# A change to a kernel

A Trainium2 kernel in Tile. Each change is traced through the code before it is run; then its result is given, and at the end why.

## The inputs

From the reference program:

~~~python
D_MODEL = 1024
BATCH = 1
SEQ = 1024
DEPTH = 2
DEC_BATCH = 8
DEC_SEQ = 8
PAST_LEN = 512
PAGE_SIZE = 128
N_META = 16
N_A_LAYERS = DEPTH // 2
N_B_LAYERS = DEPTH - N_A_LAYERS
H_A = 8
DK_A = D_MODEL // (2 * H_A)
DV_A = D_MODEL // H_A
CHUNK_A = 64
GATE_CAP = 15.0
H_B = 16
DH_B = D_MODEL // H_B
Q_BLOCK = 128
D_FF = -(-8 * D_MODEL // (3 * 256)) * 256
EPS = 1e-6
kernel_name = 'fox_mlstm_yoco_step'
_drawn_inputs = setup_inputs
def setup_inputs(seed: int = 0) -> dict:
    key = jax.random.key(seed)
    ks = jax.random.split(key, 32)
    f32 = jnp.float32
    n_pages = PAST_LEN // PAGE_SIZE
    n_phys = (DEC_BATCH * n_pages * 5) // 4
    HK, HV, HD = H_A * DK_A, H_A * DV_A, H_B * DH_B
    def nrm(k, shape, scale=1.0):
        return jax.random.normal(k, shape, f32) * scale
    def gain(k, shape):
        return 1.0 + 0.05 * jax.random.normal(k, shape, f32)
    page_table = jax.random.permutation(ks[8], n_phys)[:DEC_BATCH * n_pages].reshape(DEC_BATCH, n_pages).astype(jnp.int32)
    return {
        'x_prompt': nrm(ks[0], (BATCH, SEQ, D_MODEL)),
        'x_sample': nrm(ks[1], (DEC_BATCH, DEC_SEQ, D_MODEL)),
        'state_C': nrm(ks[2], (N_A_LAYERS, DEC_BATCH, H_A, DK_A, DV_A), 0.5),
        'state_n': nrm(ks[3], (N_A_LAYERS, DEC_BATCH, H_A, DK_A), 0.5),
        'state_m': nrm(ks[4], (N_A_LAYERS, DEC_BATCH, H_A)),
        'cache_k': nrm(ks[5], (n_phys, PAGE_SIZE, H_B, DH_B)),
        'cache_v': nrm(ks[6], (n_phys, PAGE_SIZE, H_B, DH_B)),
        'cache_logf': jax.nn.log_sigmoid(3.0 + nrm(ks[7], (n_phys, PAGE_SIZE, H_B))),
        'page_table': page_table,
        'meta_tokens': nrm(ks[9], (N_META, D_MODEL)),
        'norm_a': gain(ks[10], (N_A_LAYERS, D_MODEL)),
        'w_in_a': nrm(ks[11], (N_A_LAYERS, D_MODEL, 2 * HK + 2 * HV + 2 * H_A), D_MODEL ** -0.5),
        'b_ig_a': nrm(ks[12], (N_A_LAYERS, H_A), 0.5),
        'b_fg_a': 3.0 + nrm(ks[13], (N_A_LAYERS, H_A), 0.5),
        'mh_norm_a': gain(ks[14], (N_A_LAYERS, H_A, DV_A)),
        'w_out_a': nrm(ks[15], (N_A_LAYERS, HV, D_MODEL), HV ** -0.5),
        'norm_kv': gain(ks[16], (D_MODEL,)),
        'w_kvf': nrm(ks[17], (D_MODEL, 2 * HD + H_B), D_MODEL ** -0.5),
        'b_fg_b': 3.0 + nrm(ks[18], (H_B,), 0.5),
        'k_norm_b': gain(ks[19], (DH_B,)),
        'norm_b': gain(ks[20], (N_B_LAYERS, D_MODEL)),
        'w_qo_b': nrm(ks[21], (N_B_LAYERS, D_MODEL, HD + D_MODEL), D_MODEL ** -0.5),
        'q_norm_b': gain(ks[22], (N_B_LAYERS, DH_B)),
        'w_out_b': nrm(ks[23], (N_B_LAYERS, HD, D_MODEL), HD ** -0.5),
        'norm_ffn': gain(ks[24], (DEPTH, D_MODEL)),
        'w_gate_up': nrm(ks[25], (DEPTH, D_MODEL, 2 * D_FF), D_MODEL ** -0.5),
        'w_down': nrm(ks[26], (DEPTH, D_FF, D_MODEL), D_FF ** -0.5),
        'norm_final': gain(ks[27], (D_MODEL,)),
    }
def setup_inputs(seed=0):
    import zlib
    import numpy as np
    out = dict(_drawn_inputs(seed))
    spreads = {}
    factors = {'cache_logf': 2.945, 'norm_b': 8.0, 'q_norm_b': 8.0}
    for name, (base, spread) in spreads.items():
        noise = np.random.default_rng([zlib.crc32(name.encode()), seed]).standard_normal(out[name].shape)
        drawn = base * np.exp(spread * noise) if base else spread * noise
        out[name] = __import__('jax').numpy.asarray(drawn.astype(out[name].dtype))
    for name, factor in factors.items():
        out[name] = (out[name] * factor).astype(out[name].dtype)
    return out
~~~

## The kernel

This version passes the check below. Parts that the changes do not touch are left out, as marked.

~~~python
from contextlib import ExitStack
import concourse.bass as bass
import concourse.tile as tile
from concourse import mybir
from concourse.masks import make_identity
F32 = mybir.dt.float32
F32R = mybir.dt.float32r
I32 = mybir.dt.int32
AF = mybir.ActivationFunctionType
ALU = mybir.AluOpType
AX = mybir.AxisListType
PSUM = bass.MemoryType.PSUM
DRAM = bass.MemoryType.DRAM
P = 128
D = 1024
KT = D // P
NB, NQ = 8, 8
NS = NB * NQ
NM = 16
SEQ = 1024
T0 = NS + NM
T = T0 + SEQ
NP = NM + SEQ
TT = [(0, T0)] + [(T0 + P * i, T0 + P * (i + 1)) for i in range(SEQ // P)]
NT = len(TT)
GRP = [(0, 1, 2), (3, 4, 5), (6, 7, 8)]
TS = [(TT[g[0]][0], TT[g[-1]][1]) for g in GRP]
SL = max(b - a for a, b in TS)
HA, DK, DV = 8, 64, 128
HB, DH = 16, 64
DFF = 2816
NF = DFF // P
PAGE, NPG = 128, 4
PAST = PAGE * NPG
EPS = 1e-6
CAP = 15.0
# ... lines 37 to 42 stand in the diff
        self.n = 0
    def pool(self, name, bufs=1, **kw):
        if kw.get("space") is not DRAM:
            kw.setdefault("reuse_waits", "tile")
        return self.tc.tile_pool(name=name, bufs=bufs, **kw)
    def uid(self, s):
        self.n += 1
        return f"{s}_{self.n}"
    def mm3(self, ps, sh, sl, mh, ml, first, last):
        mm = self.nc.tensor.matmul
        mm(ps, sh, mh, start=first, stop=False)
        mm(ps, sh, ml, start=False, stop=False)
        mm(ps, sl, mh, start=False, stop=last)
    def consts(self):
        nc, I = self.nc, self.I
        c = self.ctx.enter_context(self.pool("const"))
        self.dram = self.ctx.enter_context(self.tc.tile_pool(name="scr", bufs=1, space=DRAM))
# ... lines 60 to 62 left out
        self.ones = c.tile([P, P], F32, name="ones")
        nc.vector.memset(self.ones, 1.0)
        self.eps = c.tile([P, 1], F32, name="eps")
        nc.vector.memset(self.eps, EPS)
        self.gain = c.tile([P, NG], F32, name="gain")
# ... lines 68 to 70 left out
        with self.pool("g0") as gp, self.pool("g0p", space=PSUM) as pp:
            rows = gp.tile([NG, P], F32, name="grows")
            for at, src, n in (
                (G_A, I["norm_a"][0], 8), (G_F, I["norm_ffn"].rearrange("l d -> (l d)"), 16),
                (G_KV, I["norm_kv"], 8), (G_B, I["norm_b"][0], 8), (G_FIN, I["norm_final"], 8),
                (G_MH, I["mh_norm_a"][0].rearrange("h d -> (h d)"), 8),
            ):
                nc.scalar.dma_start(rows[at : at + n, :], src.rearrange("(k p) -> k p", p=P))
            ps = pp.tile([P, NG], F32, name="gps")
            nc.tensor.transpose(ps, rows, self.ident[:NG, :NG])
            nc.vector.tensor_copy(self.gain, ps)
    def wpools(self, ctx, raw, split, **side):
        self.wp = ctx.enter_context(self.pool(self.uid("wpool"), **(side or {"side": "right"})))
        self.wbufs = (raw, split)
    def load_w(self, pieces, g=None, nk=KT, keep=None):
        nc = self.nc
        n = sum(p.shape[1] for p in pieces)
        new = lambda pool, nm, dt, bufs: pool.tile([P, max(nk * n, self.wmin)], dt, name=self.uid(nm), tag=nm, bufs=bufs)[
            :, : nk * n].rearrange("p (k n) -> p k n", k=nk)
        if self.slots:
            x = self.slot
            cut = lambda t: t[:, : nk * n].rearrange("p (k n) -> p k n", k=nk)
            raw = cut(self.slots[x % 2])
            self.slot += 1
        else:
            raw = new(self.wp, "wraw", F32, self.wbufs[0])
        if self.slots and not keep:
            hi, lo = (cut(self.slots[y]) for y in (2 + x % 4, 6 + x % 4))
        else:
            pool, bufs = (keep, 1) if keep else (self.wp, self.wbufs[1])
            hi, lo = (new(pool, nm, F32R, bufs) for nm in ("whi", "wlo"))
        o = 0
        for p in pieces:
            w = p.shape[1]
            nc.sync.dma_start(raw[:, :, o : o + w], p.rearrange("(k p) n -> p k n", p=P))
            o += w
        if g is None:
            self.split(raw, hi, lo)
        else:
            for k in range(nk):
                gk = self.gain[:, g + k : g + k + 1]
                nc.scalar.activation(hi[:, k], raw[:, k], AF.Copy, scale=gk)
                nc.vector.scalar_tensor_tensor(out=lo[:, k], in0=raw[:, k], scalar=gk, in1=hi[:, k].bitcast(F32),
                                               op0=ALU.mult, op1=ALU.subtract)
        return hi, lo
    def split(self, src, hi, lo):
        self.nc.scalar.copy(hi, src)
        self.nc.vector.tensor_tensor(out=lo, in0=src, in1=hi.bitcast(F32), op=ALU.subtract)
    def log_sigmoid(self, pool, x, shape, tag):
# ... lines 120 to 128 left out
        nc.vector.tensor_scalar(out=w, in0=q, scalar1=2.0 / 17, scalar2=2.0 / 15, op0=ALU.mult, op1=ALU.add)
        for k in (13, 11, 9, 7, 5, 3, 1):
            nc.vector.tensor_tensor(out=w, in0=w, in1=q, op=ALU.mult)
            nc.vector.tensor_scalar(out=w, in0=w, scalar1=2.0 / k, scalar2=None, op0=ALU.add)
        nc.vector.tensor_tensor(out=w, in0=w, in1=z, op=ALU.mult)
        nc.vector.scalar_tensor_tensor(out=x, in0=x, scalar=0.0, in1=w, op0=ALU.min, op1=ALU.subtract)
    def new_x(self, t):
        n = TS[t][1] - TS[t][0]
        self.X[t] = tuple(
            self.xp.tile([P, KT, n], F32R, name=self.uid(f"x{t}{s}"), tag=f"x{t}{s}") for s in "hl"
        )
        return self.X[t]
    def x_tile(self, i, k):
        t = i // 3
        o = TS[t][0]
        a, b = TT[i][0] - o, TT[i][1] - o
        xh, xl = self.X[t]
        return xh[:, k, a:b], xl[:, k, a:b]
    def fm_cols(self, ps, wh, wl, t):
        xh, xl = self.X[t]
        for k in range(KT):
            self.mm3(ps, wh[:, k, :], wl[:, k, :], xh[:, k, :], xl[:, k, :], k == 0, k == KT - 1)
    def tm_proj(self, pieces, g, pp, tag, bufs, evac, then=None):
        n = sum(p.shape[1] for p in pieces)
        halves = [
            self.load_w([p[z * 512 : (z + 1) * 512] for p in pieces], None if g is None else g + 4 * z, nk=4)
            for z in range(2)
        ]
        for i, (t0, t1) in enumerate(TT):
            m = t1 - t0
            ps = pp.tile([P, 512], F32, name=self.uid("tmps"), tag=tag, bufs=bufs)
            for k in range(KT):
                wh, wl = halves[k // 4]
                xh, xl = self.x_tile(i, k)
                self.mm3(ps[:m, :n], xh, xl, wh[:, k % 4, :], wl[:, k % 4, :], k == 0, k == KT - 1)
            evac(i, m, ps)
            if then and i % 3 == 2:
                then(i // 3)
    def add_sq(self, H, t, m, sp, x):
        nc = self.nc
        t0, t1 = TS[t]
        n = t1 - t0
        if x == 0:
            self.sums[t] = sp.tile([P, SL], F32, name=self.uid("ns"), tag="ns", bufs=2)
            nc.scalar.activation(self.sums[t][:, :n], H[t][:, m], AF.Square)
            return
        sq = sp.tile([P, SL], F32, name=self.uid("nq"), tag="nq", bufs=2)[:, :n]
# ... lines 176 to 182 stand in the diff
        ps = pp.tile([P, 512], F32, name=self.uid("nps"), tag="n")
        nc.tensor.matmul(ps[:, :n], self.ones, self.sums[t][:, :n], start=True, stop=True)
        r = sp.tile([P, SL], F32, name=self.uid("nr"), tag="nr")[:, :n]
        nc.scalar.activation(r, ps[:, :n], AF.Sqrt, scale=1.0 / D, bias=self.eps)
        for i in GRP[t]:
            yield
            rs = r[:, TT[i][0] - t0 : TT[i][1] - t0]
            nc.vector.reciprocal(rs, rs)
# ... lines 191 to 197 stand in the diff
                for k in range(2):
                    nc.vector.scalar_tensor_tensor(
                        out=y[:, k], in0=H[t][:, 2 * z + k], scalar=self.gain[:, g + 2 * z + k : g + 2 * z + k + 1],
                        in1=r, op0=ALU.mult, op1=ALU.mult)
# ... lines 202 to 207 stand in the diff
        self.hD = self.dram.tile([P, KT, T], F32, name="hD")
        self.X = {}
        self.wmin = 0
        self.slots = None
        cy, cb = ExitStack(), ExitStack()
        with ExitStack() as c1:
            self.xp = c1.enter_context(self.pool("x"))
            with ExitStack() as c2:
                vp = c2.enter_context(self.pool("vH"))
                vt = [vp.tile([P, 3 * HA * (DV + 1)], F32, name=f"vA{t}") for t in range(3)]
                heads = self.phase_a(vt)
                H = [v[:, : KT * (t1 - t0)].rearrange("p (k n) -> p k n", k=KT) for v, (t0, t1) in zip(vt, TS)]
                self.mlp(H, I["w_out_a"][0], 0, heads, cb)
            ys = cy.enter_context(self.pool("yS")).tile([P, KT, T0], F32, name="yS")
            self.phase_b(ys, cy.enter_context(self.pool("wg7")), cb)
            self.attend_prompt(ys)
            cy.close()
            hp = c1.enter_context(self.pool("H"))
            H = [hp.tile([P, KT, t1 - t0], F32, name=f"Ht{t}") for t, (t0, t1) in enumerate(TS)]
            self.mlp(H, I["w_out_b"][0], 1)
    def mlp(self, H, w, l, heads=None, cb=None):
        nc = self.nc
# ... lines 230 to 235 stand in the diff
            wp = cw.enter_context(self.pool(self.uid("slots"), side="right"))
            self.slot = 0
            slots = {x: wp.tile([P, max(self.wmin, KT * P)], F32 if x < 2 else F32R, name=self.uid("slot"))
                     for x in (range(10) if cb else (*range(2, 10), 0, 1))}
            with ExitStack() as c:
                gp = c.enter_context(self.pool(self.uid("gh")))
                wp = c.enter_context(self.pool(self.uid("wo")))
                pp = c.enter_context(self.pool(self.uid("po"), bufs=3, space=PSUM))
                load = lambda e, t: e.dma_start(H[t], self.hD[:, :, TS[t][0] : TS[t][1]])
                ws = []
                for m in range(KT):
                    cut = lambda a: a[:, : KT * P].rearrange("p (k n) -> p k n", k=KT)
                    if cb:
                        raw = wp.tile([P, KT, P], F32, name=self.uid("woraw"), tag="raw", bufs=1) if m < 4 else cut(slots[m % 2])
                    else:
                        raw = cut(slots[1 - m % 2])
                    nc.sync.dma_start(raw, w[:, m * P : (m + 1) * P].rearrange("(k p) n -> p k n", p=P))
                    if (m < 4) == bool(cb):
                        both = wp.tile([P, 2, KT, P], F32R, name=self.uid("wo2"), tag="both", bufs=4)
                        ws.append((both[:, 0], both[:, 1]))
                    else:
                        ws.append((cut(slots[2 + m % 4]), cut(slots[6 + m % 4])))
                    self.split(raw, *ws[m])
                    t = m // 3
                    if m in (1, 4, 7) and (t == 0 or not heads):
                        load(nc.gpsimd if heads else nc.sync, t)
                def unit(t, m, x):
                    n = TS[t][1] - TS[t][0]
                    ps = pp.tile([P, 512], F32, name=self.uid("pops"), tag="po")
# ... lines 265 to 271 stand in the diff
                    for x in range(3):
                        unit(0, x, x)
                        for _ in range(2):
                            gate(1)
                    while gate(1):
                        pass
                    load(nc.gpsimd, 1)
                    H2 = [2]
                    for t, m in ((0, 3), (1, 0), (1, 1), (0, 4), (1, 2), (0, 5), (1, 3), (0, 6), (1, 4), (0, 7), (1, 5),
                                 (1, 6), (1, 7)):
                        unit(t, m, m)
                        if not gate(2) and H2:
                            load(nc.gpsimd, H2.pop())
                    run = (x for t in range(2) for x in norm(t))
                else:
                    for m in range(KT):
                        unit(0, m, m)
                    run = norm(0)
                    for m in range(KT):
                        unit(1, m, m)
                        next(run, None)
# ... lines 293 to 318 stand in the diff
        return f
    return deco
@_add(Net)
def load_x(self):
    nc, I = self.nc, self.I
    with self.pool("lx", bufs=2) as lp, self.pool("lxp", bufs=2, space=PSUM) as pp:
        gr = lp.tile([P, D], F32, name="gr", bufs=1)
        nc.scalar.dma_start(gr, I["norm_a"][0].partition_broadcast(P))
        for i, (t0, t1) in enumerate(TT):
            n = t1 - t0
            if i % 3 == 0:
                self.new_x(i // 3)
            xin = lp.tile([P, D], F32, name="xin", bufs=3)
# ... lines 332 to 336 left out
            xn = lp.tile([P, D], F32, name="xn")
            r = lp.tile([P, 2], F32, name="r0")
            nc.scalar.activation(xn[:n], xin[:n], AF.Square, accum_out=r[:n, 0:1])
            nc.scalar.activation(r[:n, 1:2], r[:n, 0:1], AF.Sqrt, scale=1.0 / D, bias=self.eps[:n])
            nc.vector.reciprocal(r[:n, 1:2], r[:n, 1:2])
            nc.vector.scalar_tensor_tensor(out=xn[:n], in0=xin[:n], scalar=r[:n, 1:2], in1=gr[:n], op0=ALU.mult,
                                           op1=ALU.mult)
            hs = lp.tile([P, KT, P], F32, name="hs")
            for g in range(2):
                ks = slice(4 * g, 4 * g + 4)
# ... lines 347 to 350 left out
                o = t0 - TS[i // 3][0]
                xh, xl = self.X[i // 3]
                self.split(ps[:, :, :n], xh[:, ks, o : o + n], xl[:, ks, o : o + n])
# ... lines 354 to 357 left out
                (nc.scalar.copy if g else nc.vector.tensor_copy)(hs[:, ks, :n], ps[:, :, :n])
            nc.gpsimd.dma_start(self.hD[:, :, t0:t1], hs[:, :, :n])
@_add(Net)
def phase_a(self, vt):
    nc, I, O = self.nc, self.I, self.O
    w_in = I["w_in_a"][0]
    qkD = self.dram.tile([8, P, T], F32, name="qkD")
    ogD = self.dram.tile([8, P, T], F32, name="ogD")
    v = lambda i: vt[i // 3][:, i % 3 * HA * (DV + 1) : (i % 3 + 1) * HA * (DV + 1)].rearrange(
        "p (h d) -> p h d", h=HA)
    with ExitStack() as c3:
# ... lines 369 to 373 left out
        self.fin = (tm, den, ssq)
# ... lines 375 to 381 left out
        with ExitStack() as cw, self.pool("ppA0", bufs=4, space=PSUM) as pp:
            self.wpools(cw, 3, 4)
            self.load_x()
            for c in (3, 0, 1, 2):
                c0 = 2 * HA * DK + 256 * c
# ... lines 387 to 392 left out
        pp = c3.enter_context(self.pool("ppA", bufs=2, space=PSUM))
        self.wpools(c3, 2, 3, side="left")
        self.cache_prep()
        def qk_out():
            for m in range(8):
                wh, wl = self.load_w([w_in[:, m * P : (m + 1) * P]])
# ... lines 399 to 413 left out
        def gates_out():
            get = lambda m: self.load_w([w_in[:, (16 + m) * P : (17 + m) * P]])
            ws = [get(0)]
            for m in range(8):
                wh, wl = ws[m]
                for t, (t0, t1) in enumerate(TS):
                    n = t1 - t0
                    ps = pp.tile([P, 512], F32, name=self.uid("mmA"), tag="mmA")
                    xh, xl = self.X[t]
# ... lines 423 to 432 left out
        def heads(gp, pp, tag="gh", op=None):
            ready = []
            todo = [(t, h) for t in (0, 1, 2) for h in left[t]]
            def ahead():
# ... lines 437 to 454 left out
    nc, I = self.nc, self.I
# ... lines 456 to 468 left out
        on = sp.tile([P, PAST], F32, name="cso")
        ps = pp.tile([P, 512], F32, name="csps")
        for n in range(NPG):
            nc.tensor.transpose(ps[:, n * P : n * P + P], lp[:, n].rearrange("p b h -> p (b h)"), self.ident)
        nc.scalar.activation(lt, ps, AF.Copy, scale=-1.0)
# ... lines 474 to 480 left out
    nc, I, O = self.nc, self.I, self.O
    tm, den, ssq = self.fin
    if True:
        bias = kp.tile([P, 16], F32, name="gbias")
# ... lines 485 to 593 left out
    nc, I, O = self.nc, self.I, self.O
# ... lines 595 to 597 left out
        for _ in range(n):
# ... lines 599 to 606 left out
        load = lambda i: self.chunk_load(i, sets[i % 3], *args)
# ... lines 608 to 663 left out
    ps = pp.tile([P, P], F32, name="nnp", tag="cps")
# ... lines 665 to 671 left out
def chunk_load(self, i, rp, pp, kp, C, v, qkD, eD, wD, tm, eb=None):
    nc = self.nc
    t0, t1 = TT[i]
# ... lines 675 to 685 left out
    return dict(qk=qk, eb=eb, qw=qw, kw=kw)
@_add(Net)
def first_load(self, R, sp):
    nc, I = self.nc, self.I
# ... lines 690 to 703 left out
    ps = pp.tile([P, 512], F32, name="n0p", tag="sps")
# ... lines 705 to 753 left out
        ps = pp.tile([P, 2, DV + 1], F32, name=f"cp{i}{z}", tag="cps")
# ... lines 755 to 766 left out
def chunk_out(self, i, R, rp, pp, kp, C, v, qkD, eD, wD, tm, den, ssq, f, sp=None, exp=None):
# ... lines 768 to 770 left out
    at, qw = R["eb"], R["qw"]
    W = 96
    nps = []
    def done(ps, g, hs):
        hx = slice(hs[0], hs[0] + 3, 2)
        nc.vector.tensor_copy(den[:L, i, hx], ps[:L, :, DV])
        if i == 0:
            y = R["y"][g]
            nc.scalar.copy(y[:L], ps[:L, :, :DV])
            nps.append((y, hx))
        else:
            nc.scalar.copy(v(i)[:L, hx, :DV], ps[:L, :, :DV])
    new = lambda g: pp.tile([P, 2, DV + 1], F32, name=f"nps{i}{g}", tag="nps")
# ... lines 784 to 856 left out
    ps = pp.tile([P, P], F32, name="nnp", tag="cps")
# ... lines 858 to 864 left out
def norm_heads(self, t, v, rp):
    nc = self.nc
    tm, den, ssq = self.fin
    g = slice(3 * t, 3 * t + 3)
    rd = rp.tile([P, 3, HA], F32, name=f"rd{t}", tag="rd", bufs=1)
    f = rp.tile([P, 3, HA], F32, name=f"fA{t}", tag="fA", bufs=1)
    nc.vector.scalar_tensor_tensor(out=rd, in0=den[:, g], scalar=-1.0, in1=den[:, g], op0=ALU.mult, op1=ALU.max)
    nc.vector.tensor_tensor(out=rd, in0=rd, in1=tm[:, g, 32:40], op=ALU.max)
    nc.vector.reciprocal(rd, rd)
    nc.vector.tensor_tensor(out=f, in0=ssq[:, g], in1=rd, op=ALU.mult)
    nc.vector.tensor_tensor(out=f, in0=f, in1=rd, op=ALU.mult)
    nc.scalar.activation(f, f, AF.Sqrt, scale=1.0 / DV, bias=self.eps)
    yield
    nc.vector.reciprocal(f, f)
    nc.vector.tensor_tensor(out=f, in0=f, in1=rd, op=ALU.mult)
    for x, i in enumerate(GRP[t]):
        L = TT[i][1] - TT[i][0]
        nc.vector.tensor_tensor(
            out=v(i)[:L, :, :DV], in0=v(i)[:L, :, :DV], in1=f[:L, x, :].unsqueeze(2).broadcast_to([L, HA, DV]),
            op=ALU.mult)
        yield
@_add(Net)
def gate_head(self, t, h, v, og, gp, pp, tag):
    nc = self.nc
    yh, yl = self.X[t] if h else self.new_x(t)
    g0, g1 = TS[t]
    n = g1 - g0
    ps = pp.tile([P, 512], F32, name=self.uid("ghps"), tag=tag)
    for i in GRP[t]:
        t0, t1 = TT[i]
        nc.tensor.transpose(ps[:, t0 - g0 : t1 - g0], v(i)[: t1 - t0, h, :DV], self.ident[: t1 - t0, : t1 - t0])
    y = gp.tile([P, SL], F32, name=self.uid("yg"), tag="yg", bufs=3)
    nc.vector.scalar_tensor_tensor(out=y[:, :n], in0=ps[:, :n], scalar=self.gain[:, G_MH + h : G_MH + h + 1],
# ... lines 898 to 974 stand in the diff
    self.nc.scalar.dma_start(g, self.I["norm_final"].partition_broadcast(P))
    return g
@_add(Net)
def final(self, H, t, gr, sp, pools):
    nc, O = self.nc, self.O
    pp, pn = pools
    s0 = TS[t][0]
    ss = pn.tile([P, 512], F32, name=self.uid("fss"), tag="n")
    r = sp.tile([P, 3], F32, name=self.uid("fr"), tag="fr", bufs=2)
    nc.vector.memset(r, 1.0)
    tiles = [(x, i, TT[i][0], TT[i][1]) for x, i in enumerate(GRP[t])]
    turned = []
# ... lines 987 to 994 stand in the diff
            if (x, g) == (0, 1):
                for y, _, a, b in tiles:
                    nc.tensor.matmul(ss[: b - a, y : y + 1], self.sums[t][:, a - s0 : b - s0], self.ones[:, 0:1],
                                     start=True, stop=True)
                    nc.scalar.activation(r[: b - a, y : y + 1], ss[: b - a, y : y + 1], AF.Sqrt, scale=1.0 / D,
                                         bias=self.eps[: b - a])
                nc.vector.reciprocal(r, r)
            if x == 0 and g == 0:
                continue
            for xx, gg in (((0, 0), (0, 1)) if x == 0 else ((x, g),)):
# ... lines 1005 to 1017 stand in the diff
    self.value_scratch()
# ... lines 1019 to 1028 stand in the diff
                self.mm3(ps[:m, :256], xh, xl, wh[:, k % 4, :], wl[:, k % 4, :], k == 0, k == KT - 1)
            nc.scalar.copy(vs[:m, x], ps[:m, :256])
            for _ in norm:
                pass
        self.value_rows(vs, 3 * t, slice(0, 256))
@_add(Net)
def value_scratch(self):
    scr = lambda n, s: self.dram.tile(s, F32, name=n)
    self.vD = scr("vD", [NP, D])
    self.vsD = scr("vsD", [NS, D])
@_add(Net)
def value_rows(self, t, i0, cs):
    O = self.O
    n = t.shape[1]
    flat = lambda a: a.rearrange("t h d -> t (h d)")
    for po, so in ((flat(O["p_v"][0]), flat(O["s_v"].rearrange("b t h d -> (b t) h d"))), (self.vD, self.vsD)):
# ... lines 1045 to 1051 left out
def phase_b(self, ys, w7, cb):
    nc, I, O = self.nc, self.I, self.O
    wkv, wqo = I["w_kvf"], I["w_qo_b"][0]
    scr = lambda n, s: self.dram.tile(s, F32, name=n)
    self.kD, self.qD = ([scr(n + z, [8, P, NP]) for z in "hl"] for n in ("kD", "qD"))
    self.kS, self.qS = (scr(n, [8, P, T0]) for n in ("kS", "qS"))
    self.og2D = scr("og2D", [8, P, T])
# ... lines 1059 to 1062 left out
    with self.pool("fb", bufs=2) as fp, self.pool("fbp", bufs=2, space=PSUM) as pp:
        gn = fp.tile([P, DH], F32, name="gk", bufs=1)
        nc.scalar.dma_start(gn, I["k_norm_b"].partition_broadcast(P))
        gc = fp.tile([P, 2], F32, name="gqk", bufs=1)
# ... lines 1067 to 1070 left out
        lf = fp.tile([P, NT, HB], F32, name="lfB", bufs=1)
# ... lines 1072 to 1076 left out
        flat = lambda a: a.rearrange("t h d -> t (h d)")
        for c in (3, 1, 2):
            vs = fp.tile([P, NT, 256], F32, name=f"vst{c}", tag="vst")
# ... lines 1080 to 1093 left out
        for w, g, gi, dst, dstS in ((wkv, G_KV, 0, self.kD, self.kS), (wqo, G_B, 1, self.qD, self.qS)):
            gcol = gc[:, gi : gi + 1]
            for c in range(4):
                raw = fp.tile([P, NT, 256], F32, name=self.uid("raw"), tag="raw")
                nc.gpsimd.memset(raw[NS:, 0, :], 0.0)
                ss = fp.tile([P, NT, 4], F32, name=self.uid("ss"), tag="ss")
# ... lines 1100 to 1106 left out
                def turn(q, v4, c=c, raw=raw, gi=gi, gcol=gcol, dst=dst, dstS=dstS):
                    for hp in range(2):
# ... lines 1109 to 1116 left out
                        hi = fp.tile([P, SL], F32R, name=self.uid("bhi"), tag="bhi")
                        lo = fp.tile([P, SL], F32R, name=self.uid("blo"), tag="blo")
# ... lines 1119 to 1148 left out
        ps = pp.tile([P, 512], F32, name="og0ps", tag="b", bufs=4)
# ... lines 1150 to 1154 left out
    with self.pool("spp") as sp, self.pool("sp2", bufs=2) as s2, self.pool("gb", bufs=3) as fp, \
            self.pool("spps", bufs=2, space=PSUM) as pp:
        def gates():
            for m in range(7):
                if m == 4:
                    self.w7 = gate(7, keep=w7)
                wh, wl = gate(m) if m else w0
# ... lines 1162 to 1179 left out
    self.slots = None
@_add(Net)
def forget(self, lf):
    nc, I, O = self.nc, self.I, self.O
# ... lines 1184 to 1200 left out
        on = fp.tile([HB, NP], F32, name="onB")
# ... lines 1202 to 1205 left out
        ps = pp.tile([P, 8, HB], F32, name="fgcq", tag="fg")
# ... lines 1207 to 1210 left out
def softmax_rows(self, pool, s, n, mx, cq, tag, bufs=3, divide=True):
# ... lines 1212 to 1223 left out
    nc, I, O = self.nc, self.I, self.O
# ... lines 1225 to 1228 left out
    on = sp.tile([P, NQ], F32, name="cson")
# ... lines 1230 to 1290 left out
    nc, I, O = self.nc, self.I, self.O
# ... lines 1292 to 1301 left out
        for _ in range(n):
            next(fill, None)
    def load(b):
        if b:
            self.load_page(sk, b)
        nck = s2.tile([P, PAST], F32, name=f"nck{b}", tag="nck")
        (nc.sync if b else nc.scalar).dma_start(nck, self.csE[b])
        vp = []
        for n in range(NPG):
            p = s2.tile([P, D], F32, name=f"vp{b}{n}", tag="vp", bufs=6)
            nc.sync.dma_start(p, I["cache_v"][bass.DynSlice(self.pages[b * NPG + n], 1)].rearrange(
                "a p h d -> (a p) (h d)"))
            vp.append(p)
        Q = qb[b % 2]
        for z in range(2):
            r = slice(z * 64, z * 64 + 64)
            for u in range(2):
                c = (2 * u + z) * NQ
                nc.vector.tensor_copy(Q[r, u::2, c : c + NQ], qt[r, u::2, b * NQ : (b + 1) * NQ])
        rows[b] = dict(kp=self.page.pop(b), vp=vp, nck=nck, Q=Q)
# ... lines 1322 to 1332 left out
            R["ps"] = pp.tile([P, PAST], F32, name=f"sps{b}", tag="s", bufs=1)
        for u in range(2):
            for c in range(4):
                nc.tensor.matmul(R["ps"][32 * c : 32 * c + 32, n * PAGE : (n + 1) * PAGE], R["Q"][:, 2 * c + u, :],
                                 R["kT", n][:, 2 * c + u, :], start=(u == 0), stop=(u == 1))
# ... lines 1338 to 1340 left out
        pn = R["pn"] = pp.tile([P, 512], F32, name=f"spn{b}", tag="sn", bufs=1)
# ... lines 1342 to 1346 left out
        nc.vector.tensor_tensor_reduce(out=s[:, :PAST], in0=R["ps"], in1=R["nck"], scale=1.0, scalar=NEG, op0=ALU.add,
                                       op1=ALU.max, accum_out=mx[:, 0:1])
# ... lines 1349 to 1353 left out
        s, pn = R["s"], R["pn"]
        pt = R["pt"] = s2.tile([P, 5, P], F32, name=f"ptS{b}", tag="ptS", bufs=1)
        ps = pp.tile([P, 4, P], F32, name=f"ptp{b}", tag="kt")
# ... lines 1357 to 1361 left out
    def product(b):
        R = rows[b]
        pt = R["pt"]
        po = R["po"] = pp.tile([P, 512], F32, name=f"po{b}", tag="po", bufs=1)
        for n in range(NPG + 1):
            for c in range(4):
                src, m = (R["vp"][n], P) if n < NPG else (vn, NS)
                nc.tensor.matmul(po[32 * c : 32 * c + 32, :256], pt[:m, n, 32 * c : 32 * c + 32],
                                 src[:, 256 * c : 256 * c + 256], start=(n == 0), stop=(n == NPG))
        od = s2.tile([P, 4, DH], F32, name=f"od{b}", tag="od", bufs=1)
        nc.vector.scalar_tensor_tensor(out=od, in0=po[:, :256].rearrange("p (x d) -> p x d", x=4), scalar=R["r"],
                                       in1=dm, op0=ALU.mult, op1=ALU.mult)
        o1 = R["o1"] = s2.tile([P, DH], F32, name=f"o1{b}", tag="o1", bufs=1)
        nc.vector.tensor_reduce(out=o1, in_=od.rearrange("p x d -> p d x"), op=ALU.add, axis=AX.X)
# ... lines 1376 to 1429 left out
        nm = sp.tile([P, NM], F32, name=f"nm{g}")
# ... lines 1431 to 1442 left out
        pn = pp.tile([P, 512], F32, name=f"mps{g}", tag="sn", bufs=1)
# ... lines 1444 to 1462 left out
    for _ in fill:
# ... lines 1464 to 1500 left out
        def place_k(hp, nm=None):
# ... lines 1502 to 1528 left out
        first, firstc, firsts = {}, {}, {}
# ... lines 1530 to 1532 left out
        first[1], firstc[1] = place_k(1), place_c(1)
# ... lines 1534 to 1541 left out
        first[0] = [place_k(0, "qh")]
# ... lines 1543 to 1577 left out
                    ps = [pp.tile([P, 512], F32, name=f"sp{hp}_{qb}_{c}_{z}", tag="sp", bufs=3) for z in range(2)]
# ... lines 1579 to 1759 left out
    arrays, I, O = {}, {}, {}
# ... lines 1761 to 1763 left out
        I[name] = nc.dram_tensor(f"in_{name}", a.shape, _mybir.dt.from_np(a.dtype), kind="ExternalInput").ap()
# ... lines 1765 to 1770 left out
~~~

## The check

Each version is built for the chip and then run in the instruction-level simulator with its race detector on. The run must end, and the outputs must be finite and agree with the reference within bounds. A version can fail by a data race, a semaphore race, a deadlock, NaN or inf, wrong values, a read of memory that it has not written, or a refusal by the build. The simulator fills memory that was never written with NaN and refuses most reads of bytes that still belong to an earlier tile. Tile gives a tile its slot at its first write; tiles of one tag take their slots in the order in which the code first writes them, while other ready work may be reordered; a deadlock over slots is found when the kernel is built.

## Change 1, to the kernel above

~~~diff
--- before.py
+++ after.py
@@ -37,6 +37,33 @@
 NEG = -1.0e30
 G_A, G_F, G_KV, G_B, G_FIN, G_MH = 0, 8, 24, 32, 40, 48
 NG = 56
+class PairWeights:
+    def __init__(self, net, w, slots, H):
+        self.net, self.w = net, w
+        cut = lambda t, a=0: t[:, a : a + KT * P].rearrange("p (k n) -> p k n", k=KT)
+        flat = [h.rearrange("p k n -> p (k n)") for h in H]
+        self.raw = [(cut(slots[0]), cut(slots[1])), (cut(flat[0]), cut(flat[0], KT * P)),
+                    (cut(flat[2], 4 * SL), cut(flat[1], 2 * KT * P))]
+        self.both = [(cut(slots[2 + i]), cut(slots[6 + i])) for i in range(4)]
+    def load(self, x):
+        c0 = x % 2 * DFF + x // 2 * 2 * P
+        for i, r in enumerate(self.raw[x % 3]):
+            self.net.nc.sync.dma_start(r, self.w[:, c0 + i * P : c0 + i * P + P].rearrange("(k p) n -> p k n", p=P))
+    def split(self, x, i):
+        self.net.split(self.raw[x % 3][i], *self.both[i])
+    def sums(self, x):
+        r1, r2 = self.raw[x % 3]
+        (a11, a12), (a21, a22) = ((r[:, :4], r[:, 4:]) for r in (r1, r2))
+        tt = self.net.nc.gpsimd.tensor_tensor
+        tt(out=a22, in0=a21, in1=a22, op=ALU.add)
+        tt(out=a21, in0=a11, in1=a21, op=ALU.subtract)
+        tt(out=a11, in0=a22, in1=a11, op=ALU.subtract)
+        tt(out=a12, in0=a12, in1=a11, op=ALU.subtract)
+    def split_sums(self, x):
+        for i in range(2):
+            self.net.split(self.raw[x % 3][i], *self.both[2 + i])
+    def parts(self, x):
+        return self.both[:2], self.both[2:]
 class Net:
     def __init__(self, ctx, tc, I, O):
         self.ctx, self.tc, self.nc, self.I, self.O = ctx, tc, tc.nc, I, O
@@ -176,7 +203,7 @@
         nc.scalar.activation(sq, H[t][:, m], AF.Square)
         s = self.sums[t][:, :n]
         (nc.vector if x == KT - 1 else nc.gpsimd).tensor_tensor(out=s, in0=s, in1=sq, op=ALU.add)
-    def norm_x(self, H, t, g, sp, pp):
+    def norm_x(self, H, t, g, sp, pp, inplace=False):
         nc = self.nc
         t0, t1 = TS[t]
         n = t1 - t0
@@ -191,7 +218,7 @@
         xh, xl = self.new_x(t)
         for z in range(4):
             ks = slice(2 * z, 2 * z + 2)
-            y = sp.tile([P, 2, SL], F32, name=self.uid("ny"), tag="ny", bufs=3)[:, :, :n]
+            y = H[t][:, ks] if inplace else self.ny(self.uid("ny"))[:, :, :n]
             if g is None:
                 nc.vector.tensor_tensor(out=y, in0=H[t][:, ks], in1=r.unsqueeze(1).broadcast_to([P, 2, n]), op=ALU.mult)
             else:
@@ -202,6 +229,41 @@
             nc.scalar.copy(xh[:, ks, :], y)
             yield
             nc.vector.tensor_tensor(out=xl[:, ks, :], in0=y, in1=xh[:, ks, :].bitcast(F32), op=ALU.subtract)
+    def norm_two(self, H, g, sp, pp, Tx):
+        nc = self.nc
+        y1, y2 = H[1], H[2]
+        ps = pp.tile([P, 512], F32, name=self.uid("nps"), tag="n")
+        nc.tensor.matmul(ps[:, :SL], self.ones, self.sums[2], start=True, stop=True)
+        r = sp.tile([P, SL], F32, name=self.uid("nr"), tag="nr")
+        nc.scalar.activation(r, ps[:, :SL], AF.Sqrt, scale=1.0 / D, bias=self.eps)
+        for x in range(3):
+            yield
+            nc.vector.reciprocal(r[:, x * P : x * P + P], r[:, x * P : x * P + P])
+        xh, xl = self.new_x(2)
+        lo, hi = slice(0, 4), slice(4, 8)
+        for k in range(KT):
+            nc.vector.scalar_tensor_tensor(out=y2[:, k], in0=y2[:, k], scalar=self.gain[:, g + k : g + k + 1], in1=r,
+                                           op0=ALU.mult, op1=ALU.mult)
+        yield
+        sub = lambda e, o, a, b: e.tensor_tensor(out=o, in0=a, in1=b, op=ALU.subtract)
+        sub(nc.vector, y1[:, lo], y2[:, lo], y1[:, lo])
+        t2 = []
+        for z in range(2):
+            t = self.ny(self.uid("t2"))
+            sub(nc.vector, t, y2[:, 4 + 2 * z : 6 + 2 * z], y1[:, 2 * z : 2 * z + 2])
+            self.split(t, *(y[:, 2 * z : 2 * z + 2] for y in Tx[2]))
+            t2.append(t)
+        yield
+        for z in range(2):
+            ks = slice(2 * z, 2 * z + 2)
+            sub(nc.gpsimd, y2[:, ks], y2[:, 4 + 2 * z : 6 + 2 * z], y2[:, ks])
+            self.split(y2[:, ks], xh[:, ks], xl[:, ks])
+        self.split(y1[:, lo], *Tx[1])
+        for z in range(2):
+            ks = slice(4 + 2 * z, 6 + 2 * z)
+            sub(nc.gpsimd, y1[:, ks], y1[:, ks], t2[z])
+            self.split(y1[:, ks], *(y[:, 2 * z : 2 * z + 2] for y in Tx[4]))
+        self.split(y2[:, hi], xh[:, hi], xl[:, hi])
     def run(self):
         nc, tc, I, O, ctx = self.nc, self.tc, self.I, self.O, self.ctx
         self.consts()
@@ -230,6 +292,7 @@
         self.sums = {}
         with self.pool(self.uid("nsp")) as sp, self.pool(self.uid("npp"), bufs=2, space=PSUM) as pn, \
                 self.tc.manual_schedule(engines={mybir.EngineType.PE}):
+            self.ny = lambda nm: sp.tile([P, 2, SL], F32, name=nm, tag="ny", bufs=3)
             if cb:
                 self.wmin = 4 * 272
             cw = cb or ExitStack()
@@ -265,7 +328,11 @@
                     self.fm_cols(ps[:, :n], *ws[m], t)
                     nc.vector.tensor_tensor(out=H[t][:, m], in0=H[t][:, m], in1=ps[:, :n], op=ALU.add)
                     self.add_sq(H, t, m, sp, x)
-                norm = lambda t: self.norm_x(H, t, G_F + 8 * l, sp, pn)
+                    if t == 2:
+                        nc.gpsimd.dma_start(self.hD[:, m, TS[t][0] : TS[t][1]], H[t][:, m])
+                    elif x == KT - 1:
+                        nc.gpsimd.dma_start(self.hD[:, :, TS[t][0] : TS[t][1]], H[t])
+                norm = lambda t: self.norm_x(H, t, G_F + 8 * l, sp, pn, inplace=t == 1)
                 if heads:
                     gate = heads(gp, c.enter_context(self.pool("ghp", bufs=2, space=PSUM)), "gh",
                                  lambda n: sp.tile([P, 2, SL], F32, name=n, tag="ny", bufs=3)[:, 0])
@@ -293,26 +360,32 @@
                     for _ in run:
                         pass
                     run = norm(1)
-                first = []
+                weights = PairWeights(self, self.I["w_gate_up"][l], slots, H)
                 for x, m in enumerate((4, 5, 6, 7, 0, 1, 2, 3) if cb else range(KT)):
                     unit(2, m, x)
                     for _ in range(2):
                         next(run, None)
-                    if x in (3, 5):
-                        self.slots = slots
-                        first.append(self.load_w([self.I["w_gate_up"][l][:, (x == 5) * DFF : (x == 5) * DFF + P]]))
+                    if x == 3:
+                        weights.load(0)
+                    elif x == 5:
+                        weights.split(0, 0)
+                        weights.split(0, 1)
+                        weights.sums(0)
                 for _ in run:
                     pass
+                weights.split_sums(0)
+                self.slots = slots
             with cw if not cb else ExitStack():
                 each = lambda t, m: self.add_sq(H, t, m, sp, m)
+                begin = lambda Tx: self.norm_two(H, G_F + 8 * l, sp, pn, Tx)
                 if cb:
                     def after(t):
                         nc.gpsimd.dma_start(self.hD[:, :, TS[t][0] : TS[t][1]], H[t])
                         return self.norm_x(H, t, None, sp, pn)
-                    self.ffn(H, l, first, norm(2), each, after, self.first_values)
+                    self.ffn(H, l, weights, begin, each, after, self.first_values)
                 else:
                     fin = self.final_setup(sp)
-                    self.ffn(H, l, first, norm(2), each, None, lambda fp, pp, last: self.final(H, last, fin, sp, (pp, pn)))
+                    self.ffn(H, l, weights, begin, each, None, lambda fp, pp, last: self.final(H, last, fin, sp, (pp, pn)))
 def _add(cls):
     def deco(f):
         setattr(cls, f.__name__, f)
@@ -898,77 +971,162 @@
                                    in1=og[:, :n], op0=ALU.mult, op1=ALU.mult)
     self.split(y[:, :n], yh[:, h, :], yl[:, h, :])
 @_add(Net)
-def ffn(self, H, l, first, begin, each, after, end):
+def ffn(self, H, l, weights, begin, each, after, end):
     nc, I = self.nc, self.I
-    wg, wd = I["w_gate_up"][l], I["w_down"][l]
-    CH = 2
-    with self.pool(f"ffn{l}", bufs=2) as fp, self.pool(f"ffnp{l}", bufs=3, space=PSUM) as pp:
-        acts = {}
-        def gate_up(f):
-            ah = fp.tile([P, T], F32R, name=f"ah{l}_{f}", tag="ah", bufs=4)
-            al = fp.tile([P, T], F32R, name=f"al{l}_{f}", tag="al", bufs=4)
-            ss = {}
-            w = dict(enumerate(first)) if f == 0 else {}
-            order = [(u, t) for u in range(2) for t in range(3)]
-            if f == 0:
-                order = [(0, 0), (0, 1), (1, 0), (1, 1), (0, 2), (1, 2)]
-            for x, (u, t) in enumerate(order):
-                for _ in range(3 if f == 0 and x in (1, 2) else 99 if f == 0 and x == 3 else 0):
-                    next(begin, None)
-                if u not in w:
-                    c0 = u * DFF + f * P
-                    w[u] = self.load_w([wg[:, c0 : c0 + P]])
-                t0, t1 = TS[t]
-                n = t1 - t0
-                ps = pp.tile([P, 512], F32, name=self.uid("fps"), tag="f")
-                self.fm_cols(ps[:, :n], *w[u], t)
+    wd = I["w_down"][l]
+    size = [b - a for a, b in TS]
+    flat = [h.rearrange("p k n -> p (k n)") for h in H]
+    hT = [self.dram.tile([P, NF, n], F32, name=f"hT{l}_{t}") for t, n in enumerate(size)]
+    with self.pool(f"ffn{l}") as fp, self.pool(f"ffnp{l}", space=PSUM) as pp:
+        Tx = {x: tuple(fp.tile([P, 4, SL], F32R, name=f"T{l}_{x}{s}") for s in "hl") for x in (2, 1, 4)}
+        fs = [fp.tile([P, SL], F32, name=f"fs{l}_{x}") for x in range(3)]
+        fs += [flat[0][:, 2048 : 2048 + SL]] + [flat[2][:, a : a + SL] for a in (0, SL, 2 * SL, 3 * SL, 2560)]
+        fs += [flat[1][:, a * SL : a * SL + SL] for a in range(5)]
+        turn = [0]
+        def place():
+            turn[0] += 1
+            return fs[(turn[0] - 1) % len(fs)]
+        begin = begin(Tx)
+        bank = lambda nm, tag: pp.tile([P, 512], F32, name=self.uid(nm), tag=tag, bufs=2 if tag == "f" else 4)
+        def product(ps, w, x, first):
+            mm = nc.tensor.matmul
+            for k in range(4):
+                for i, (a, b) in enumerate(((0, 0), (0, 1), (1, 0))):
+                    mm(ps, w[a][:, k], x[b][:, k], start=first and k == i == 0, stop=k == 3 and i == 2,
+                       skip_group_check=True)
+        keep = {}
+        def unit(x, hooks):
+            u, f = x % 2, x // 2 * 2
+            a, s = weights.parts(x)
+            half = lambda w, z: tuple(y[:, 4 * z : 4 * z + 4] for y in w)
+            add = lambda o, i, j: nc.vector.tensor_tensor(out=o, in0=i, in1=j, op=ALU.add)
+            def done(t, i, o, src):
+                n = size[t]
                 if u == 0:
-                    s = fp.tile([P, SL], F32, name=self.uid("fs"), tag="fs", bufs=4)
-                    nc.scalar.activation(s[:, :n], ps[:, :n], AF.Silu)
-                    ss[t] = s
+                    nc.scalar.activation(o[:, :n], src[:, :n], AF.Silu)
+                    keep[t, i] = o
                 else:
-                    s = ss[t]
-                    nc.vector.tensor_tensor(out=s[:, :n], in0=ps[:, :n], in1=s[:, :n], op=ALU.mult)
-                    self.split(s[:, :n], ah[:, t0:t1], al[:, t0:t1])
-            acts[f] = (ah, al)
-        def down(c0, c1):
-            last = c1 - c0 > 1
-            hv = [[self.load_w([wd[c * CH * P : (c + 1) * CH * P, z * 512 : z * 512 + 512]], nk=CH)
-                   for c in range(c0, c1)] for z in range(2)]
-            nk = CH * (c1 - c0)
-            steps = iter(())
-            for z0 in ((None,) if last else (0, 1)):
-                for t, (t0, t1) in enumerate(TS):
-                    for m in (range(8) if last else range(4 * z0, 4 * z0 + 4)):
-                        ms = slice((m % 4) * P, (m % 4) * P + P)
-                        ps = pp.tile([P, 512], F32, name=self.uid("dps"), tag="d")
-                        o = ps[:, : t1 - t0]
-                        for k in range(nk):
-                            wh, wl = hv[m // 4][k // CH]
-                            ah, al = acts[c0 * CH + k]
-                            self.mm3(o, wh[:, k % CH, ms], wl[:, k % CH, ms], ah[:, t0:t1], al[:, t0:t1], k == 0,
-                                     k == nk - 1)
-                        nc.vector.tensor_tensor(out=H[t][:, m], in0=H[t][:, m], in1=o, op=ALU.add)
-                        if last:
-                            each(t, m)
-                            next(steps, None)
-                            if after is None and t and m == 1:
-                                end(fp, pp, t - 1)
-                    if last and after is None:
-                        if t == 2:
-                            end(fp, pp, t)
-                    elif last:
-                        for _ in steps:
-                            pass
-                        steps = after(t)
-            if last and after:
-                end(fp, pp, steps)
-        NC = NF // CH
-        for f in range(NF):
-            gate_up(f)
-            if f >= CH and f % CH == 0 and f // CH < NC - 1:
-                down(f // CH - 1, f // CH)
-        down(NC - 2, NC)
+                    nc.vector.tensor_tensor(out=o[:, :n], in0=src[:, :n], in1=keep[t, i][:, :n], op=ALU.mult)
+                    nc.sync.dma_start(hT[t][:, f + i], o[:, :n])
+            def whole(i):
+                ps = bank("fps", "f")
+                self.fm_cols(ps[:, : size[0]], *a[i], 0)
+                done(0, i, place() if u == 0 else keep[0, i], ps)
+            x1, x2 = self.X[1], self.X[2]
+            b = {}
+            v = {}
+            def m1():
+                b[1] = bank("m1", "d")[:, :SL]
+                product(b[1], half(a[0], 0), half(x1, 0), True)
+                v["c"] = place()
+                nc.scalar.copy(v["c"], b[1])
+            def m2():
+                product(b[1], half(a[0], 1), half(x1, 1), False)
+                done(1, 0, place() if u == 0 else keep[1, 0], b[1])
+            def m6():
+                b[2] = bank("m6", "d")[:, :SL]
+                product(b[2], half(s[0], 0), Tx[2], True)
+                add(v["c"], v["c"], b[2])
+            def m7():
+                b[3] = bank("m7", "d")[:, :SL]
+                product(b[3], half(s[1], 0), half(x2, 0), True)
+                v["u"] = place()
+                add(v["u"], v["c"], b[3])
+            def m5():
+                b[4] = bank("m5", "d")[:, :SL]
+                product(b[4], half(s[1], 1), Tx[1], True)
+                add(v["u"], v["u"], b[4])
+                done(2, 1, v["u"], v["u"])
+            def m4():
+                product(b[3], half(a[1], 1), Tx[4], False)
+                o = place()
+                add(o, v["c"], b[3])
+                done(1, 1, o, o)
+            def m3():
+                product(b[4], half(s[0], 1), half(x2, 1), False)
+                add(v["c"], v["c"], b[4])
+                done(2, 0, v["c"], v["c"])
+            steps = [lambda: whole(0), lambda: whole(1), m1, m6, m2, m7, m5, m4, m3]
+            if x == 0:
+                steps = [steps[y] for y in (0, 2, 1, 4, 3, 5, 6, 7, 8)]
+            for y, g in enumerate(steps):
+                g()
+                for h in hooks.get(y, ()):
+                    h()
+        cut = lambda ts, n: [tuple(y[:, i * 2 * SL : i * 2 * SL + 2 * SL] for y in ts) for i in range(n)]
+        spl = lambda t: [y.rearrange("p k n -> p (k n)") for y in t]
+        def places():
+            xt = [self.X[t] for t in range(3)]
+            x0, x1, x2 = (cut(spl(xt[t]), n) for t, n in ((0, 3), (1, 4), (2, 4)))
+            a = [y for x in (2, 1, 4) for y in cut(spl(Tx[x]), 2)] + x2
+            return [x0 + x1 + a[:4], a[4:] + x1 + a[:1], a[1:] + a[:1] + a[1:2]], a[2]
+        NC = NF // 2
+        seq = [(t, z, c) for t in range(3) for z in range(2)
+               for c in ((*range(1, NC), 0) if (t, z) == (2, 1) else range(NC))]
+        where = []
+        wpart, hpart = {}, {}
+        def fetch(i):
+            if i >= len(seq):
+                return
+            t, z, c = seq[i]
+            if not where:
+                where.extend(places())
+            if z == 0 or (t, c) == (2, 0):
+                n = size[t]
+                r = self.ny(f"hr{l}_{i}").rearrange("p k n -> p (k n)")[:, : 2 * n].rearrange("p (k n) -> p k n", k=2)
+                nc.gpsimd.dma_start(r, hT[t][:, 2 * c : 2 * c + 2])
+                y = where[1] if z else where[0][t][c]
+                hpart[t, c] = tuple(p[:, : 2 * n].rearrange("p (k n) -> p k n", k=2) for p in y)
+                self.split(r, *hpart[t, c])
+            wpart[i] = self.load_w([wd[2 * c * P : 2 * c * P + 2 * P, 512 * z : 512 * z + 512]], nk=2)
+        ahead = 2
+        for x in range(NF):
+            hooks = {}
+            if x == 0:
+                weights.load(1)
+                hooks = {0: [lambda: [next(begin, None) for _ in range(3)]], 1: [lambda: list(begin)],
+                         2: [lambda: weights.load(2)]}
+            elif x + 2 < NF:
+                weights.load(x + 2)
+            if x + 1 < NF:
+                hooks.setdefault(4, []).append(lambda x=x: weights.split(x + 1, 0))
+                hooks.setdefault(7, []).extend([lambda x=x: weights.split(x + 1, 1), lambda x=x: weights.sums(x + 1)])
+                hooks.setdefault(8, []).append(lambda x=x: weights.split_sums(x + 1))
+            else:
+                hooks = {4: [lambda: fetch(0)], 7: [lambda: fetch(1)]}
+                self.slot = 0
+            unit(x, hooks)
+        for t in range(3):
+            nc.gpsimd.dma_start(H[t], self.hD[:, :, TS[t][0] : TS[t][1]])
+        steps = iter(())
+        acc = {}
+        for i, (t, z, c) in enumerate(seq):
+            fetch(i + ahead)
+            n = size[t]
+            lead, last = i % NC == 0, i % NC == NC - 1
+            wh, wl = wpart.pop(i)
+            ah, al = hpart[t, c]
+            for m in range(4):
+                if lead:
+                    acc[m] = bank("dps", "d")
+                o = acc[m][:, :n]
+                ms = slice(m * P, m * P + P)
+                for k in range(2):
+                    self.mm3(o, wh[:, k, ms], wl[:, k, ms], ah[:, k], al[:, k], lead and k == 0, last and k == 1)
+                if last:
+                    nc.vector.tensor_tensor(out=H[t][:, 4 * z + m], in0=H[t][:, 4 * z + m], in1=o, op=ALU.add)
+                    each(t, 4 * z + m)
+            if z == 0:
+                next(steps, None)
+            if last and z == 1:
+                for _ in steps:
+                    pass
+                steps = after(t) if after else end(fp, pp, t)
+        if after:
+            end(fp, pp, steps)
+        else:
+            for _ in steps:
+                pass
 @_add(Net)
 def final_setup(self, sp):
     g = sp.tile([P, D], F32, name="gfin")
@@ -987,8 +1145,8 @@
     for x, i, t0, t1 in tiles:
         L = t1 - t0
         for g in range(2):
-            ps = (pn.tile([P, 512], F32, name=self.uid("fin"), tag="n") if (x, g) == (1, 1) else
-                  pp.tile([P, 512], F32, name=self.uid("fin"), tag="f"))
+            d = t == 2 and x
+            ps = pp.tile([P, 512], F32, name=self.uid("fin"), tag="d" if d else "f", bufs=4 if d else 2)
             for k in range(4):
                 nc.tensor.transpose(ps[:L, k * P : k * P + P], H[t][:, 4 * g + k, t0 - s0 : t1 - s0], self.ident)
             turned.append(ps)
@@ -1005,13 +1163,14 @@
                 _, ii, a, b = tiles[xx]
                 L = b - a
                 gs = slice(gg * 512, gg * 512 + 512)
-                o = sp.tile([P, 2, SL], F32, name=self.uid("ny"), tag="ny", bufs=3).rearrange("p k t -> p (k t)")[:, :512]
+                o = self.ny(self.uid("ny")).rearrange("p k t -> p (k t)")[:, :512]
                 nc.vector.scalar_tensor_tensor(out=o[:L], in0=turned[2 * xx + gg][:L], scalar=r[:L, xx : xx + 1],
                                                in1=gr[:L, gs], op0=ALU.mult, op1=ALU.mult)
                 if ii == 0:
                     nc.sync.dma_start(O["y_sample"].rearrange("b t d -> (b t) d")[:, gs], o[:NS])
                 else:
                     nc.sync.dma_start(O["y_prompt"][0, (ii - 1) * P : ii * P, gs], o)
+        yield
 @_add(Net)
 def first_values(self, fp, pp, norm):
     nc = self.nc
@@ -1019,10 +1178,10 @@
     w = self.I["w_kvf"]
     halves = [self.load_w([w[z * 512 : (z + 1) * 512, D : D + 256]], G_KV + 4 * z, nk=4) for z in range(2)]
     for t in range(3):
-        vs = fp.tile([P, T], F32, name=f"vf{t}", tag="ah", bufs=4)[:, :768].rearrange("p (i d) -> p i d", i=3)
+        vs = self.ny(f"vf{t}").rearrange("p k t -> p (k t)").rearrange("p (i d) -> p i d", i=3)
         for x, i in enumerate(GRP[t]):
             m = TT[i][1] - TT[i][0]
-            ps = pp.tile([P, 512], F32, name=self.uid("tmps"), tag="f")
+            ps = pp.tile([P, 512], F32, name=self.uid("tmps"), tag="f", bufs=2)
             for k in range(KT):
                 wh, wl = halves[k // 4]
                 xh, xl = self.x_tile(i, k)
~~~

### Trace

1. Hunks in order.
 - `PairWeights`: raw weight pairs in slots 0/1, `flat[0]`, and `flat[2]`/`flat[1]`; splits in slots 2-9.
 - `norm_x` gains `inplace`, writing y into `H[t]`.
 - `norm_two`: normalises `H[2]`, calls `new_x(2)`, forms differences in H[1], H[2], "ny" tiles and `Tx`.
 - `mlp`: defines `self.ny`, stores H to `hD`, calls `weights.load(0)`, the splits and the sums.
 - `ffn`: rewritten. `Tx` tiles, `fs` places, PSUM tags "f" (2) and "d" (4), DRAM `hT`, nine steps per unit, then the down product.
 - `final` becomes a generator and takes "d"/"f" banks; `first_values` takes its `vs` from "ny".

2. Is the algebra right? `sums` gives a22=A21+A22 (S1), a21=A11-A21 (S3), a11=S1-A11 (S2), a12=A12-S2 (S4). `norm_two` gives T1=B12-B11 in y1 low, T2=B22-T1 in `Tx[2]`, T3=B22-B12 in y2 low, and B21-T2=-T4 in y1 high. The steps m1+m2 give C11, and c becomes P1+P6. Then u=c+P7+P5 is C22, o=c+(P7-P4) is C21, and c+(P5+P3) is C12. All four are the seven-product identities, and the `done` pairs (1,0), (2,1), (1,1), (2,0) match. The algebra closes.

3. Do the reopened accumulations hold? `product(b[1], ..., False)` adds after `nc.scalar.copy(v["c"], b[1])`. The Trainium skill's PSUM page says a matmul without `first_mm` adds where the bit is set, and that `last_mm` has no observable effect. Each of b[1] to b[4] has its own bank, so no other group's start clears those bits. Banks: "f" 2 + "d" 4 + `npp` 2 = 8, which is exactly the eight of PSUM.

4. Do the borrowed places overlap? TS widths are 80+256=336, 384 and 384, so `flat[0]` holds 2688 elements and the others 3072.
 - Raw 1 takes flat[0] 0..2048; raw 2 takes flat[2] 1536..2560 and flat[1] 2048..3072.
 - `fs` takes flat[0] 2048..2432, flat[2] 0..1536 and 2560..2944, and flat[1] 0..1920.
 - These are disjoint. H itself is saved before reuse: t=0 and 1 whole at `x == KT - 1`, and t=2 by column block, each ahead of the destructive normalisation. Those stores are reads, so later writes wait for them.

5. Which X tiles does unit 0 read? `unit` executes `x1, x2 = self.X[1], self.X[2]` once, before `for y, g in enumerate(steps)`. `begin = begin(Tx)` only creates the generator. It first advances in the hook `0: [lambda: [next(begin, None) for _ in range(3)]]`. Those three advances stop at the yields of `for x in range(3)`. The hook at y=1, `list(begin)`, then runs the last reciprocal and reaches `xh, xl = self.new_x(2)`. `new_x` does `self.X[t] = tuple(...)`, so it rebinds the dictionary entry and leaves the tuple held by local `x2` unchanged. Question: does a later line refresh `x2` within unit 0? None does. m7 and m3 close over the local, so both read the old X[2], the input of the output projection used by `unit(2, m, x)`.

6. What does that old handle do to slots? `self.xp` is `self.pool("x")` with bufs=1, and the tags are `x2h` and `x2l`. The new pair can take its slot only when the old pair's last reader is done. Unit 0's order is `(0, 2, 1, 4, 3, 5, 6, 7, 8)`: whole(0), m1, whole(1), m2, m6, m7, m5, m4, m3. Old X[2] is read by m7 (`half(x2, 0)`) and by m3 (`half(x2, 1)`), so it is freed only after m3. The first writes of the new pair are `self.split(y2[:, ks], xh[:, ks], xl[:, ks])` in `norm_two`, traced at y=1. They have to wait for m3.

7. If that were all, would it merely yield stale values? Unit 0's later steps might finish without the new pair, so the places need counting. In unit 0, u=0:
 - whole(0) takes `fs[0]`, m1's c takes `fs[1]`, whole(1) takes `fs[2]`;
 - m2's result takes `fs[3]` = flat[0] 2048..2432;
 - m6 takes none;
 - m7's `v["u"] = place()` takes `fs[4]` = `flat[2][:, 0:SL]`.
 SL is 384 and H[2] is 384 wide, so `fs[4]` is exactly `y2[:, 0]`. The z=0 split from step 6 reads `y2[:, 0:2]`. It is traced before m7's `add(v["u"], v["c"], b[3])`, so that add must wait for the split to read the bytes.

8. Following the chain to m3:
 - m3 runs `product(b[4], half(s[0], 1), half(x2, 1), False)`. It writes the bank that m5's `add(v["u"], v["u"], b[4])` reads, so m3 waits for that add.
 - m5's add reads and writes u, so it waits for m7's `add(v["u"], v["c"], b[3])`.
 - m7's add overwrites `y2[:, 0]`, so it waits for the split of y2 low.
 - That split writes the new X[2], so it waits for the old X[2] to be freed.
 - The old X[2] is freed after its last reader, m3.
 The chain returns to m3. No reordering of ready ACT, DVE or Pool work breaks it, because every edge is a data edge or the single-buffer slot; PE order is not even needed.

9. Could an edge be absent? Could the split read bytes other than u's? In both `mlp` calls `flat` is a rearranged view of the H given to `norm_two`; for `cb` it is a view of `vt[2]`, and otherwise the `Ht2` tile. It is the same tile and the same columns. Could m3 miss the old tile? X[2] was set by an earlier `new_x(2)`, since `unit(2, ...)` consumed it through `fm_cols`, and `half(x2, 1)` slices both of its members. Could the "x" pool have two slots? `self.pool("x")` passes no bufs, and `def pool(self, name, bufs=1` supplies 1; the tiles pass none either. Each edge stands.

10. Remaining places.
 - In units x≥1 the capture occurs after `new_x(2)`, so it is current; only unit 0 is affected.
 - `weights.load(2)` writes flat[2] 1536..2560, which `norm_two` also reads, so it stalls behind `self.split(y2[:, hi], xh[:, hi], xl[:, hi])` but adds no new cycle.
 - The Pool `tensor_tensor` operands are all in SBUF, which GpSimd may access.
 - In the down part, load_w with nk=2, n=512 needs 1024 elements, and slots hold at least 1024.
 - Each `hr` tile holds at most 2*384 elements, the size of "ny". `vs` is 2*384 = 3*256.
 - SBUF change: `Tx` adds 3*2*4*384*4 = 36864 bytes and `fs` 4608, while the removed ah/al freed 8*1104*4 = 35328 and the old "fs" 4*1536 = 6144. The net is zero bytes.

11. Weighing. The arithmetic, banks and space hold. The fault is the early capture of `self.X[2]`. On its own it would give unit 0 wrong operands, but with the one-slot `x2h`/`x2l` tags and `fs[4]` lying on `y2[:, 0]`, it closes a cycle on every schedule. It is met in the first `ffn` call, and a slot deadlock is found when the kernel is built, before any value is computed. The forecast is deadlock, with wrong values as the runner-up should the slot somehow be granted.

Verdict before the run: it deadlocks (chance of passing: 4 in 100).

### Result

The version deadlocked.

~~~text
DeadlockException: Deadlock detected!
Tile x2h_435_5772 (needed by I-5805, InstTensorCopy from kernel.py::144) is waiting for a slot of tag 'x2h' of pool 'x' (bufs=1); all of that tag's slots are held by x2h_355_4966.
If the tiles on a line above must be live at the same time, raise bufs= for their tag or give some of them another tag.
  line 1926, in kernel: with tile.TileContext(nc) as tc:
~~~

## Trying a fix

Steps 5 to 8 found it: `x2h_355_4966` is the old `X[2]` that unit 0 captured, and `x2h_435_5772` is the pair from `norm_two`, refused the one slot of `x2h`. Reading `self.X[2]` inside m7 and m3 supplies the current operand and frees the slot.

~~~diff
--- before.py
+++ after.py
@@ -1013,5 +1013,5 @@
                 self.fm_cols(ps[:, : size[0]], *a[i], 0)
                 done(0, i, place() if u == 0 else keep[0, i], ps)
-            x1, x2 = self.X[1], self.X[2]
+            x1 = self.X[1]
             b = {}
             v = {}
@@ -1030,5 +1030,5 @@
             def m7():
                 b[3] = bank("m7", "d")[:, :SL]
-                product(b[3], half(s[1], 0), half(x2, 0), True)
+                product(b[3], half(s[1], 0), half(self.X[2], 0), True)
                 v["u"] = place()
                 add(v["u"], v["c"], b[3])
@@ -1044,5 +1044,5 @@
                 done(1, 1, o, o)
             def m3():
-                product(b[4], half(s[0], 1), half(x2, 1), False)
+                product(b[4], half(s[0], 1), half(self.X[2], 1), False)
                 add(v["c"], v["c"], b[4])
                 done(2, 0, v["c"], v["c"])
~~~

`list(begin)` rebinds `X[2]` at y=1, before m7 at y=5 and m3 at y=8, so the old pair's last readers are the `unit(2, m, x)` products, already traced. `X[1]` is not rebound until the down product. No tile or byte is added. Four "d" banks and three "ny" tiles still cover what is live at once. A later fault that the deadlock hid, in the down product or `final`, is the remaining risk. Chance of passing: 82 in 100.

The patched version passed the check.

The patched version passed, so the reads of `self.X[2]` inside m7 and m3 remove the cycle and leave the values within bounds; it was not run on a chip. The patch cures the fault for the check. It adds no wait beyond the one that `m7` and `m3` need for their operand, and it gives up no part of the change. Dropping `x2` and the two later reads belong together; no hunk was tested alone.

## Why change 1 failed

The deciding rule is the check's: a tile takes its slot at its first write. With one slot, every reader of the old tile must be able to finish before that write.

Before the change, `fm_cols` ran `xh, xl = self.X[t]` at each call, and the order for `f == 0` put `(0, 2), (1, 2)` after `begin` was drained. Those products therefore met the new pair.

On a chip. The build stops while the instructions are being ordered, so no program exists and nothing reaches a chip.

The trace in hindsight. The real cause was reached. The deciding steps that hold are 5 to 8.

The failing run settles step 9's doubt about a second slot. It does not print the edges through the places, so that part of step 8 rests on the code. The patched version's pass bears out that the arithmetic and the space hold.

To carry over. When a function stores tile handles in locals and then runs hooks that rebind the same entry with a new tile of the same tag, check which handle each later step reads and, where the tag has no free slot, whether the old tile's last read can come before the new tile's first write.
